# A change to a kernel

A Trainium2 kernel in Tile. Each change is traced through the code before it is run; then its result is given, and at the end why.

## The inputs

From the reference program:

~~~python
D_MODEL = 1024
BATCH = 1
SEQ = 4096
DEPTH = 1
DEC_BATCH = 8
DEC_SEQ = 8
PAST_LEN = 4096
PAGE_SIZE = 128
HEAD_DIM = 64
ATTN_HEADS = D_MODEL // 128
KV_HEADS = max(1, ATTN_HEADS // 4)
Q_PER_KV = ATTN_HEADS // KV_HEADS
ATTN_DIM = ATTN_HEADS * HEAD_DIM
KV_DIM = KV_HEADS * HEAD_DIM
WINDOW = 128
ATTN_BLOCK = WINDOW
MEM_HEADS = 4
MEM_DIM = MEM_HEADS * HEAD_DIM
N_MEM = 256
CONV_DIM = D_MODEL - ATTN_DIM - MEM_DIM
CONV_W = 3
CONV_BUF = CONV_W - 1
MIX_DIM = CONV_DIM + ATTN_DIM + MEM_DIM
IN_DIM = 4 * CONV_DIM + 2 * ATTN_DIM + 2 * KV_DIM + 2 * MEM_DIM
RMS_EPS = 1e-6
kernel_name = "hymba_conv_swa_sink_memxattn_step"
_drawn_inputs = setup_inputs
def setup_inputs(seed: int = 0) -> dict:
    key = jax.random.key(seed)
    ks = jax.random.split(key, 20)
    f32 = jnp.float32
    nrm = lambda k, shp, sc: jax.random.normal(k, shp, f32) * sc
    return {
        "x_prompt": nrm(ks[0], (BATCH, SEQ, D_MODEL), 1.0),
        "x_sample": nrm(ks[1], (DEC_BATCH, DEC_SEQ, D_MODEL), 1.0),
        "mem_prompt": nrm(ks[2], (BATCH, N_MEM, D_MODEL), 1.0),
        "cache_win_k": nrm(ks[3], (DEPTH, DEC_BATCH, WINDOW, KV_HEADS, HEAD_DIM), 1.0),
        "cache_win_v": nrm(ks[4], (DEPTH, DEC_BATCH, WINDOW, KV_HEADS, HEAD_DIM), 1.0),
        "state_conv": nrm(ks[5], (DEPTH, DEC_BATCH, CONV_BUF, CONV_DIM), 1.0),
        "cache_mem_k": nrm(ks[6], (DEPTH, DEC_BATCH, N_MEM, MEM_HEADS, HEAD_DIM), 1.0),
        "cache_mem_v": nrm(ks[7], (DEPTH, DEC_BATCH, N_MEM, MEM_HEADS, HEAD_DIM), 1.0),
        "norm_pre": 1.0 + nrm(ks[8], (DEPTH, D_MODEL), 0.05),
        "norm_post": 1.0 + nrm(ks[9], (DEPTH, D_MODEL), 0.05),
        "norm_mem": 1.0 + nrm(ks[10], (DEPTH, D_MODEL), 0.05),
        "w_in": nrm(ks[11], (DEPTH, D_MODEL, IN_DIM), D_MODEL ** -0.5),
        "conv_w": nrm(ks[12], (DEPTH, CONV_W, CONV_DIM), CONV_W ** -0.5),
        "attn_sinks": nrm(ks[13], (DEPTH, ATTN_HEADS), 0.5),
        "w_mem_kv": nrm(ks[14], (DEPTH, D_MODEL, 2 * MEM_DIM), D_MODEL ** -0.5),
        "w_out": nrm(ks[15], (DEPTH, MIX_DIM, D_MODEL), MIX_DIM ** -0.5),
    }
def setup_inputs(seed=0):
    import zlib
    import numpy as np
    out = dict(_drawn_inputs(seed))
    spreads = {}
    factors = {'attn_sinks': 8.0}
    for name, (base, spread) in spreads.items():
        noise = np.random.default_rng([zlib.crc32(name.encode()), seed]).standard_normal(out[name].shape)
        drawn = base * np.exp(spread * noise) if base else spread * noise
        out[name] = jnp.asarray(drawn.astype(out[name].dtype))
    for name, factor in factors.items():
        out[name] = (out[name] * factor).astype(out[name].dtype)
    return out
~~~

## The kernel

This version passes the check below. Parts that the changes do not touch are left out, as marked.

~~~python
from contextlib import ExitStack
import concourse.bass as bass
import concourse.tile as tile
from concourse import mybir
from concourse.masks import make_identity
from concourse._compat import with_exitstack
F32 = mybir.dt.float32
F32R = mybir.dt.float32r
U8 = mybir.dt.uint8
AF = mybir.ActivationFunctionType
ALU = mybir.AluOpType
AX = mybir.AxisListType
P = 128
D = 1024
KT = D // P
KH = KT // 2
HD = 64
NS = 64
NB = 8
NT = 4096 + NS
HW = 260
XR = 320
NBLK = NT // (2 * HW)
CT = 256
NCH = 4096 // CT
# ... lines 26 to 29 left out
NP_ = len(PRODUCTS)
PHASES = (((8, 9), (14, 15), (16, 17), (12, 13)), ((0, 1), (2, 3), (4, 5), (6, 7)), ((10, 11), (18, 19), (20, 21)))
PLAIN_BLOCKS = 2
# ... lines 33 to 35 left out
def hybrid_layer(ctx: ExitStack, tc: tile.TileContext, a: dict):
    nc = tc.nc
    TE, V, S, G, DMA = nc.tensor, nc.vector, nc.scalar, nc.gpsimd, nc.sync
    const = ctx.enter_context(tc.tile_pool(name="const", bufs=1))
    tiny = ctx.enter_context(tc.tile_pool(name="tiny", bufs=3))
# ... lines 41 to 48 left out
    diag = const.tile([P, 2 * HW], F32, name="mix_s")
# ... lines 50 to 57 left out
    wa = ctx.enter_context(tc.tile_pool(name="wa", bufs=3 * NP_))
# ... lines 59 to 64 left out
    hxp = pa.enter_context(tc.tile_pool(name="hx", bufs=4))
# ... lines 66 to 69 left out
    def z_pool(where, name, w=2):
        return where.enter_context(tc.tile_pool(name=name, bufs=1))
# ... lines 72 to 110 left out
    late = []
# ... lines 112 to 130 left out
    def w_split(w, raw):
        copy = S.copy(w[:, 0], raw)
# ... lines 133 to 135 left out
    def w_load(ph, qi, o, queue=DMA):
        pair = PHASES[ph][qi]
        raw = temp(f"wr{ph}_{qi}{o}")[:, :512]
# ... lines 139 to 157 left out
    sums_of = {}
# ... lines 159 to 167 left out
    def x_load(ph, b, o, parts=KH):
# ... lines 169 to 171 left out
        while g < g0 + HW:
            src, off, n = (a["xt0"], g, 320) if g < 320 else (a["xt"][(g - 320) // 384], (g - 320) % 384, 384)
# ... lines 174 to 226 left out
    def rows_product(b):
        acc = rows[b]
# ... lines 229 to 253 left out
        in_turn(V.tensor_tensor(x, x, rb.unsqueeze(1).to_broadcast([P, KH, HW]), op=ALU.mult))
# ... lines 255 to 273 left out
        V.tensor_tensor(lo, src, f(hi), op=ALU.subtract)
# ... lines 275 to 282 left out
    def evict(p, banks, z1, z2):
        c = banks[:, :, :HW]
        h = lambda z, half: z[:, :, half]
        add = lambda dst, other: V.tensor_tensor(dst, c, other, op=ALU.add)
# ... lines 287 to 314 left out
        V.tensor_tensor(lo, z, f(hi), op=ALU.subtract)
# ... lines 316 to 326 left out
        S.activation(th, z, AF.Tanh, scale=0.5)
        V.scalar_tensor_tensor(th, th, 1.0, z, op0=ALU.add, op1=ALU.mult)
# ... lines 329 to 337 left out
        S.activation(th, zg, AF.Tanh, scale=0.5)
        V.scalar_tensor_tensor(zg, th, 1.0, zg, op0=ALU.add, op1=ALU.mult)
    def finish_conv(b, ct, zc, zh, zg, zb):
# ... lines 341 to 344 left out
        V.scalar_tensor_tensor(zg, zb, 0.5, zg, op0=ALU.mult, op1=ALU.mult)
# ... lines 346 to 359 left out
        acc = temp(f"cacc{b}_{ct}")[:, :n]
# ... lines 361 to 398 left out
    steps = [(ph, b, p) for ph in range(3) for b in range(0 if ph else PLAIN_BLOCKS, NBLK) for p in range(NP_)]
# ... lines 400 to 430 left out
    def next_block(ph, b, p):
        nph, nb = (ph, b + 1) if b + 1 < NBLK else (ph + 1, 0)
        load = lambda o: lambda: x_of(nph, nb, o)
# ... lines 434 to 456 left out
    raw0, zz, pending, h0, kept = {}, {}, {}, {}, {}
# ... lines 458 to 469 left out
    def first_fill(o, q, raw=None):
# ... lines 471 to 496 left out
    def plain_jobs(b, s):
# ... lines 498 to 501 left out
        sums = lambda q, k: [lambda: first_sums(q, k)]
# ... lines 503 to 560 left out
    in_order.enter_context(tc.manual_schedule(engines={mybir.EngineType.PE, mybir.EngineType.DVE, mybir.EngineType.SP,
                                                       mybir.EngineType.Activation, mybir.EngineType.Pool}))
    x_of(0, 0, "B11", 2)
    first_w("A21")
    S.mul(tiny.tile([P, 8], F32, tag="mx", name="table"), mhalf, 1.0)
# ... lines 566 to 580 left out
    pending[0] = [*ends[:2], *z_rows(1, 0), *ends[2:]]
    ends = finish(0, 1, zz[1], 0)
    pending[1], pending[2] = ends[:3], ends[3:]
    pending[3] = [lambda: first_sums(3, 1), lambda: first_fills(3, "S4")]
# ... lines 585 to 587 left out
    third = {}
    def third_start():
# ... lines 590 to 602 left out
        third["pre"] = right.enter_context(tc.tile_pool(name="pre", bufs=1, side="right"))
        parts = [third["pre"].tile([P, 12, P], F32, tag="q", name=f"mparts{i}", bufs=2) for i in range(2)]
# ... lines 605 to 613 left out
        third[k] = xm, wm
# ... lines 615 to 620 left out
        tc.keep_in_program_order(S.activation(t, t, AF.Square, accum_out=mss[:, i : i + 1]))
# ... lines 622 to 625 left out
    def mem_product(k):
        if k == 0:
            third["acc"] = [third["ps"].tile([P, 512], F32, tag="m", name=f"mem_acc{m}") for m in range(2)]
# ... lines 629 to 636 left out
        V.tensor_tensor(wl, wm, f(wh), op=ALU.subtract)
# ... lines 638 to 647 left out
        third["keys"] = third["mem"].tile([P, 512], F32, tag="wm", name="mkeys").rearrange("p (m n) -> p m n", m=2)
        for m in range(2):
            for o, dst, n in ((third["keys"][:, m], "o_memk", 0), (third["mkv"][:, m], "o_memv", 256)):
                V.tensor_scalar(o, third["acc"][m][:, n : n + 256], mss[:, 2 * m : 2 * m + 1], None, op0=ALU.mult)
                store(a[dst][m * P : (m + 1) * P, :], o)
    def mem_keys():
        mk, keys = third["mk"], third["keys"]
# ... lines 655 to 658 left out
        for hh in range(2):
            src = t[hh * 64 : hh * 64 + 64].rearrange("p j m k -> p j (m k)")
# ... lines 661 to 665 left out
    def third_jobs(b, p):
        n = NP_ * (b - 1) + p
        jobs = []
        at = {4 * k // 3: k for k in range(KT)}
# ... lines 670 to 700 left out
        for left, right_, both in chunk.pairs():
# ... lines 702 to 727 left out
    def wo_load(j):
        h, k = divmod(j, KT)
        if 10 <= j < 14:
            if j % 2 == 0:
                third["raw"] = hxp.tile([P, KH, HW], F32, tag="hx", name=f"wor{j}").rearrange("p k n -> p (k n)")
# ... lines 733 to 750 left out
    def gains_load():
        third["gpost"] = wa.tile([P, 2, 512], F32, tag="w", name="gpost").rearrange("p a n -> p (a n)")
        DMA.dma_start(third["gpost"], a["gpost"].partition_broadcast(P))
    def input_projection():
        for i, (ph, b, p) in enumerate(steps):
# ... lines 756 to 787 left out
            if i > 0 and steps[i - 1][0] == 1 and steps[i - 1][1] == NBLK - 1:
                o = PRODUCTS[steps[i - 1][2]][0]
                for q in range(len(PHASES[2])):
                    load, fill = lambda q=q, o=o: next_load(2, q, o), lambda q=q, o=o: next_fill(2, q, o)
# ... lines 792 to 810 left out
            for q in quads:
                w = min(2, len(quads) - q // 2 * 2)
                if q % 2 == 0:
                    if p < 2:
                        zz[b][q // 2][1 - p] = z_tile(w, f"z{ph}_{b}_{q}_{1 - p}")
                    acc = accumulator(i, w, f"c{ph}_{b}_{q}_{p}")
# ... lines 817 to 835 left out
    chunks = {}
    def open_attention():
# ... lines 838 to 842 left out
        ps = {tag: ctx.enter_context(tc.tile_pool(name=f"ps{tag}", bufs=n, space=bass.MemoryType.PSUM))
              for tag, n in (("w", 2), ("x", 1), ("z", 2))}
        vp = ctx.enter_context(tc.tile_pool(name="vp", bufs=4, side="right"))
        yp = ctx.enter_context(tc.tile_pool(name="yp", bufs=2, side="right"))
        wt = att.enter_context(tc.tile_pool(name="wt", bufs=6))
        places = {tag: att.enter_context(tc.tile_pool(name=tag, bufs=1 if tag == "p" else 2)) for tag in ("sm", "p", "yn", "pt", "pv")}
        sums = {tag: att.enter_context(tc.tile_pool(name=tag, bufs=1)) for tag in ("s3", "s4", "sum")}
        bp = {"k": att.enter_context(tc.tile_pool(name="keys", bufs=1)), "vT": att.enter_context(tc.tile_pool(name="vT", bufs=1))}
        mixp = att.enter_context(tc.tile_pool(name="mixp", bufs=1))
        late = att.enter_context(tc.tile_pool(name="late", bufs=1))
# ... lines 853 to 869 left out
    def both_values(o, left, right):
        n = len(left)
        for i in range(n):
            for half, steps in enumerate((left, right)):
                v, p = steps[i]
                cs = slice(64 * half, 64 * half + 64)
                TE.matmul(o[cs], v[:, cs], p, start=i == 0, stop=i == n - 1, tile_position=(0, 64 * half))
    left = []
# ... lines 878 to 880 left out
    class Chunk:
# ... lines 882 to 887 left out
            self.vT = pool.tile([P, CT], F32, tag="vT", name=f"vT{self.c}")
            DMA.dma_start(self.vT, vd[:, self.ts])
        def load_all_keys(self):
            self.kst = third["pre"].tile([P, 4, P + CT], F32R, tag="k", name="kst0")
            G.memset(f(self.kst[:, :, 0:P]), 0.0)
            self.fill_keys(G, self.kst[:, :, P:], NS, CT)
        def fill_keys(self, queue, dst, t0, n):
            for kvh in range(2):
                for half in range(2):
                    src = qd[:, 0, kvh * 64 : kvh * 64 + 64, t0 : t0 + n].rearrange("a p n -> p a n")
# ... lines 898 to 904 left out
        def load_queries(self, i):
            self.q[i] = third["pre"].tile([P, 12, P], F32R, tag="q", name=f"q{self.c}_{i}", bufs=2)
            t = self.t0 + i * P
            heads = lambda part, j: qd[part, j : j + 2, :, t : t + P].rearrange("j (v d) n -> d j v n", v=2)
            for part in range(2):
                for n, (o, j) in enumerate(((0, 1), (4, 3), (8, 5))):
                    half = (n == 2) ^ part
                    dst, src = self.q[i][64 * half : 64 * half + 64, o : o + 4, :].rearrange("p (j v) n -> p j v n", v=2), heads(part, j)
# ... lines 913 to 916 left out
        def load_mix(self):
            if self.c % 2 == 0:
                self.mix = place.rearrange("p a k n -> p (a k n)")[:, : KT * CT].rearrange("p (k n) -> p k n", k=KT)
            else:
                self.mix = mixp.tile([P, KT, CT], F32, tag="mix", name=f"mix{self.c}")
# ... lines 922 to 997 left out
        def window_pair(self, i):
            steps = [[], []]
# ... lines 1000 to 1007 left out
        def band_values(self, i, steps, o, gated=True):
            o = o.rearrange("p a (h q) -> p a h q", h=4)
            for n in range(2):
                for kvh in range(2):
                    cs = slice(64 * kvh, 64 * kvh + 64)
# ... lines 1013 to 1015 left out
            for n in range(2):
                for kvh in range(2):
                    cs, rs = slice(64 * kvh, 64 * kvh + 64), slice(64 - 64 * n, 128 - 64 * n)
# ... lines 1019 to 1026 left out
        def window_unit(self, i, kvh, steps):
# ... lines 1028 to 1031 left out
            for half in range(2):
                s = psum("s", f"ws{b}_{kvh}_{half}") if self.c == 0 else ss[:, half]
                s3 = s.rearrange("p (h k) -> p h k", h=2)
# ... lines 1035 to 1068 left out
        def window_masks(self, b, kvh, t, steps):
# ... lines 1070 to 1073 left out
            if not first:
# ... lines 1075 to 1077 left out
                steps.append((self.vts[i], pv if self.c == 0 else pv.rearrange("p (h q) -> p h q", h=4)))
            G.affine_select(p3, p3, pattern=[[0, 4], [1, P]], compare_op=ALU.is_ge, fill=0.0, base=0, channel_multiplier=-1)
            steps.append((self.vts[i + 1], pt if self.c == 0 else p3))
        def window_scores(self, i):
# ... lines 1082 to 1087 left out
            for kvh, part in ((0, 0), (1, 0), (0, 1), (1, 1)):
                for _, col, bank in sorted(t for t in tasks if t[0] == kvh):
                    r = slice(64 * bank, 64 * bank + 64) if part else slice(0, P)
# ... lines 1091 to 1095 left out
        def window_probabilities(self, i):
            b, w = 2 * self.c + i, self.ws
            self.sms = [work([P, 4, P], "sm", f"sm{b}_{kvh}") for kvh in range(2)]
            for kvh, sm in enumerate(self.sms):
                s4, sm4 = w[kvh].rearrange("p a (h k) -> p a h k", h=2), sm.rearrange("p (a h) k -> p a h k", a=2)
                S.copy(sm4, s4[:, :, :, P : 2 * P])
                V.copy_predicated(sm4, third["wmask"].unsqueeze(1).to_broadcast([P, 2, 2, P]), s4[:, :, :, 0:P])
            dens = [self.window_exps(b, kvh, sm) for kvh, sm in enumerate(self.sms)]
            finish_block(True)
            for kvh, sm in enumerate(self.sms):
# ... lines 1106 to 1118 left out
        def memory_transposes(self, i):
# ... lines 1120 to 1125 left out
            S.copy(self.xp.rearrange("p j a n -> p j (a n)"), tx)
            self.pts = [p.rearrange("p a (h n) -> p a h n", h=2) for p in self.xps]
        def window_turns(self, i):
            b = 2 * self.c + i
            self.steps = [[], []]
# ... lines 1131 to 1134 left out
            for kvh in range(2):
                self.window_masks(b, kvh, tw[:, kvh], self.steps[kvh])
        def products(self, i):
            banks = two_banks("x", f"wo{self.c}_{i}")
            o = banks[:, :, :CT].rearrange("p a (h q) -> p a h q", h=4)
            for n in range(2):
                for kvh in range(2):
                    cs, rs = slice(64 * kvh, 64 * kvh + 64), slice(64 - 64 * n, 128 - 64 * n)
                    v, p3 = self.steps[kvh][n]
                    TE.matmul(o[cs, 1 - n], v[rs, cs], p3[rs, :, 64 - 64 * n : 128 - 64 * n], start=True, stop=False,
                              tile_position=(64 - 64 * n, 64 * kvh))
            for n in range(2):
                for kvh in range(2):
                    cs = slice(64 * kvh, 64 * kvh + 64)
                    v, p3 = self.steps[kvh][n]
                    TE.matmul(o[cs, n], v[:, cs], p3[:, :, 64 * n : 64 * n + 64], start=False, stop=True,
# ... lines 1151 to 1156 left out
        def gates(self, i, banks):
            self.band_gate(i, banks[:, :, :CT].rearrange("p a (h q) -> p a h q", h=4))
            gate = self.mix[:, 2:4, i * P : i * P + P]
            V.tensor_tensor(gate, gate, banks[:, 0, CT:].rearrange("p (j n) -> p j n", j=2), op=ALU.mult)
    def half_load(h):
        c, i = divmod(h, 2)
        if c < NCH:
            if i == 0:
                chunks[c] = Chunk(c)
            keys = [lambda: chunks[c].load_keys(i)] + ([chunks[c].load_values] if i == 0 else [])
            queries = lambda: chunks[c].load_queries(i)
            for fn in (queries, *keys) if c == 2 else (*keys, queries):
                fn()
    def transpose_to(dst, srcs, name):
# ... lines 1171 to 1175 left out
        S.copy(dst, t[: srcs[0][1], :off])
    def sample_tokens():
        zs, lo = third["zs"], work([P, 4, P], "sm", "zs_lo").rearrange("p a n -> p (a n)")[:, : 7 * NS].rearrange("p (a n) -> p a n", n=NS)
        cols = lambda x: x[:, :, :NS].rearrange("j p n -> p j n")
        for part, (q, k, m) in enumerate(((zs[:, 0:4], zs[:, 4:5], zs[:, 10:12]), (lo[:, 0:4], lo[:, 4:5], lo[:, 5:7]))):
            for dst, j0, j1 in ((q, 3, 7), (k, 0, 1), (m, 1, 3)):
                DMA.dma_start(dst, cols(f(qd[part, j0:j1])))
        DMA.dma_start(zs[:, 5], vd[:, :NS])
        DMA.dma_start(zs[:, 6:10], cols(md[4:8]))
        DMA.dma_start(zs[:, 12:14], cols(md[2:4]))
        V.tensor_tensor(zs[:, 0:5], zs[:, 0:5], lo[:, 0:5], op=ALU.add)
        V.tensor_tensor(zs[:, 10:12], zs[:, 10:12], lo[:, 5:7], op=ALU.add)
    def sample_mem(bh):
        zs, nb = third["zs"], NB // 2
        km = [third["pre"].tile([P, 12, P], F32, tag="q", name=f"skm{bh}{j}", bufs=2).rearrange("p a n -> p (a n)")[:, : nb * CT]
# ... lines 1191 to 1193 left out
        p, on, pt = first[:, 0], first[:, 1], second[:, 0]
        qb = second[:, 1].rearrange("p (j b c) -> p j b c", j=2, b=nb)
        vm = place.rearrange("p a k n -> p (a k n)")[:, : KT * CT].rearrange("p (a b n) -> p a b n", a=2, b=nb)
        bs = slice(nb * bh, nb * bh + nb)
# ... lines 1198 to 1200 left out
        G.memset(qb, 0.0)
        for j in range(2):
            for hh in range(2):
                r = slice(hh * 64, hh * 64 + 64)
                G.tensor_copy(qb[r, j, :, (2 * j + hh) * 8 : (2 * j + hh) * 8 + 8],
# ... lines 1206 to 1214 left out
        V.tensor_scalar(nm[:, 0:1], mx[:, 0:1], -SCALE, None, op0=ALU.mult)
        S.activation(p, s, AF.Exp, bias=nm[:, 0:1], scale=SCALE, accum_out=den[:, 0:1])
        V.reciprocal(rd[:, 0:1], den[:, 0:1])
        V.tensor_scalar(p, p, rd[:, 0:1], None, op0=ALU.mult)
# ... lines 1219 to 1228 left out
        S.copy(on, o)
# ... lines 1230 to 1234 left out
        for j in range(2):
            for hh in range(2):
                r = slice(hh * 64, hh * 64 + 64)
                c0 = (2 * j + hh) * 8
                V.scalar_tensor_tensor(mix_s[r, 2 + j, :].rearrange("p (b t) -> p b t", b=NB)[:, bs], t4[r, j, :, c0 : c0 + 8],
                                       0.5, zs[r, 12 + j, :].rearrange("p (b t) -> p b t", b=NB)[:, bs],
                                       op0=ALU.mult, op1=ALU.mult)
        yield
    def sample_window():
        zs = third["zs"]
        keys = third["pre"].tile([P, 4, P + CT], F32, tag="k", name="skc").rearrange("p a n -> p (a n)")
        kc = keys[:, : NB * P].rearrange("p (b k) -> p b k", b=NB)
        qb = keys[:, NB * P :].rearrange("p (b c) -> p b c", b=NB)
        DMA.dma_start(kc, a["cwk"])
        raw = third["pre"].tile([P, 12, P], F32, tag="q", name="smaskf", bufs=2).rearrange("p a n -> p (a n)")[:, : 4 * 192]
        DMA.dma_start(raw, a["smask"].rearrange("p a n -> p (a n)"))
        scol = third["scol"]
        msk = bp["vT"].tile([P, 4 * CT], U8, tag="vT", name="smask")[:, : 4 * 192].rearrange("p (a n) -> p a n", a=4)
        G.memset(qb, 0.0)
        for j in range(4):
            for kvh in range(2):
                r = slice(kvh * 64, kvh * 64 + 64)
                c0 = (kvh * 4 + j) * 8
                G.tensor_copy(qb[r, :, c0 : c0 + 8], zs[r, j, :].rearrange("p (b t) -> p b t", b=NB))
        G.tensor_copy(msk, raw.rearrange("p (a n) -> p a n", a=4))
        tc.keep_in_program_order(V.tensor_scalar(scol[:, 1:2], scol[:, 0:1], -1.0, None, op0=ALU.mult))
        yield
        vc = bp["k"].tile([P, 4, CT], F32, tag="k", name="svc").rearrange("p a n -> p (a n)").rearrange("p (b k) -> p b k", b=NB)
        DMA.dma_start(vc, a["cwv"])
        vn = vp.tile([P, P], F32, tag="v", name="svn")[:64]
        transpose_to(vn, [(zs[:, 5, :], 64)], "svnt")
        sms = [work([P, 4, P], "sm", f"ssm{half}").rearrange("p a n -> p (a n)")[:, : 2 * 192] for half in range(2)]
        sms = [t.rearrange("p (a n) -> p a n", a=2) for t in sms]
        sm = [sms[i // 2][:, i % 2] for i in range(4)]
        both = []
        for half in range(2):
            s = psum("s", f"sws{half}")
            s3 = s.rearrange("p (h k) -> p h k", h=2)
            both.append(s3)
            for i in range(2):
                pr = 2 * half + i
                for b2 in range(2):
                    tc.keep_in_program_order(TE.matmul(s3[b2 * 64 : b2 * 64 + 64, i, 0:P], qb[:, 2 * pr + b2, :], kc[:, 2 * pr + b2, :],
                                                       start=True, stop=True, tile_position=(0, 64 * b2)))
        for half, s3 in enumerate(both):
            for i in range(2):
                pr = 2 * half + i
                tc.keep_in_program_order(TE.matmul(s3[:, i, P:192], qb[:, 2 * pr : 2 * pr + 2, :].rearrange("p b c -> p (b c)"),
                                                   zs[:, 4, :], start=True, stop=True))
            S.copy(sms[half], s3[:, :, 0:192])
        mx = tiny.tile([P, 4], F32, tag="mx", name="swmx")
        for half in range(2):
            V.copy_predicated(sms[half], msk[:, 2 * half : 2 * half + 2], third["negs"][:, :, 0:1].to_broadcast([P, 2, 192]))
            V.tensor_reduce(mx[:, 2 * half : 2 * half + 2], sms[half], axis=AX.X, op=ALU.max)
        nm = tiny.tile([P, 4], F32, tag="nm", name="swnm")
        V.tensor_scalar(nm, mx, -SCALE, scol[:, 1:2], op0=ALU.mult, op1=ALU.min)
        es = tiny.tile([P, 4], F32, tag="es", name="swes")
        S.activation(es, nm, AF.Exp, bias=scol[:, 0:1])
# ... lines 1293 to 1295 left out
        V.tensor_tensor(den, den, es, op=ALU.add)
        rd = tiny.tile([P, 4], F32, tag="rd", name="swrd")
        V.reciprocal(rd, den)
        for i in range(4):
            V.tensor_scalar(sm[i], sm[i], rd[:, i : i + 1], None, op0=ALU.mult)
# ... lines 1301 to 1313 left out
        for j in range(4):
            for kvh in range(2):
                r = slice(kvh * 64, kvh * 64 + 64)
                c0 = (kvh * 4 + j) * 8
                V.scalar_tensor_tensor(mix_s[r, 4 + j, :].rearrange("p (b t) -> p b t", b=NB), o3[r, :, c0 : c0 + 8], 0.5,
                                       zs[r, 6 + j, :].rearrange("p (b t) -> p b t", b=NB), op0=ALU.mult, op1=ALU.mult)
        tc.keep_in_program_order(DMA.dma_start(a["o_kn"], zs[:, 4:6, :]))
        tc.keep_in_program_order(DMA.dma_start(a["o_kc"], a["cwk_nat"]))
        tc.keep_in_program_order(DMA.dma_start(a["o_vc"], a["cwv_nat"]))
        yield
    class Block:
        def __init__(self, b):
            self.b, self.m = b, NS if b == 32 else P
        def load(self):
            b, m = self.b, self.m
            if b == 32:
                self.xr = wa.tile([P, 2, 512], F32, tag="w", name="xr32").rearrange("p a n -> p (a n)")
            else:
                self.xr = yp.tile([P, D], F32, tag="xr", name=f"xr{b}")
            DMA.dma_start(self.xr[:m], a["x_s"] if b == 32 else a["x_p"][b * P : (b + 1) * P, :])
        def split(self):
            parts = lambda n: wa.tile([P, 2, 512], F32R, tag="w", name=n).rearrange("p a (b n) -> p (a b) n", n=P)
            b = self.b
            if b == 32:
                both = mixp.tile([P, KT, CT], F32R, tag="mix", name="mh_s")
                hi, plus = both[:, :, :P], both[:, 0:2, P:]
                raw = sums["sum"].tile([P, 512], F32, tag="sum", name="sum_s")[:, : 2 * NS].rearrange("p (a n) -> p a n", a=2)
                G.tensor_tensor(raw, mix_s[:, 0:2], mix_s[:, 2:4], op=ALU.add)
                for h, src in ((hi, mix_s), (plus, raw)):
                    S.copy(h[:, :, 0:NS], src)
                    V.tensor_tensor(h[:, :, NS:P], src, f(h[:, :, 0:NS]), op=ALU.subtract)
                own = [hi[:, k] for k in range(KT)]
# ... lines 1346 to 1350 left out
            src = chunks[b // 2].mix[:, :, (b % 2) * P : (b % 2) * P + P]
            hi, lo = parts(f"mh{b}"), parts(f"ml{b}")
            S.copy(hi, src)
            V.tensor_tensor(lo, src, f(hi), op=ALU.subtract)
            self.hl = [hi, lo]
        def run(self, starts):
# ... lines 1357 to 1360 left out
            for p in range(2):
                cs = slice(512 * p, 512 * p + 512)
                acc = psum("z", f"y{b}_{p}")
                for k in range(KT):
                    starts.get((p, k), lambda: None)()
                    if m < P:
                        l, w = self.terms[p][k]
                        for r in range(2):
                            TE.matmul(acc, l, w[:, r], start=k + r == 0, stop=k + r == KT)
# ... lines 1370 to 1372 left out
                    for i, (l, r) in enumerate(((0, 0), (1, 0), (0, 1))):
                        TE.matmul(acc, self.hl[l][:, k], wo[k][p][:, r], start=k + i == 0, stop=k + i == KT + 1)
                if m < P:
                    S.copy(yn[:m, cs], acc[m : 2 * m])
                    V.tensor_tensor(acc[:m], acc[:m], yn[:m, cs], op=ALU.add)
                V.tensor_tensor(yn[:m, cs], acc[:m], gpost[:m, cs], op=ALU.mult)
                S.activation(acc[:m], acc[:m], AF.Square, scale=float(D) ** -0.5, accum_out=st[:m, p : p + 1])
            self.factor(st)
            left.append(lambda queued: self.finish(yn, st, dst, queued))
        def factor(self, st, p=1):
            m = self.m
            V.tensor_scalar(st[:m, 3:4], st[:m, 0:1], st[:m, p : p + 1], EPS, op0=ALU.add, op1=ALU.add)
            G.tensor_tensor(st[:m, 3:4], st[:m, 3:4], mhalf[:m, 0:1], op=ALU.pow)
        def finish(self, yn, st, dst, queued, last=False):
            m = self.m
            for cs in (slice(0, 512), slice(512, D)) if last else (slice(0, D),):
                x = V.scalar_tensor_tensor(self.xr[:m, cs], yn[:m, cs], st[:m, 3:4], self.xr[:m, cs], op0=ALU.mult, op1=ALU.add)
                if queued:
                    tc.keep_in_program_order(x)
                DMA.dma_start(dst[:, cs], self.xr[:m, cs])
    class Pair:
        def __init__(self, c):
            self.c = c
        def parts(self, name):
# ... lines 1397 to 1404 stand in the diff
            self.a11, self.a22 = t[:, :, 0:2], t[:, :, 2:4]
            self.lows(self.a22, self.mix(slice(0, 2), 1))
            self.lows(self.a11, self.mix(slice(2, 4), 0))
        def sums_of(self, raw, t, *terms):
            raw = raw[:, : t.shape[2] * P].rearrange("p (b n) -> p b n", n=P)
            n = t.shape[2] // len(terms)
            for i, (x, y, op) in enumerate(terms):
                G.tensor_tensor(raw[:, n * i : n * i + n], x, y, op=op)
            self.lows(t, raw)
        def row_sums(self):
            t = self.parts("pr")
            self.rows = [t[:, :, 0:2], t[:, :, 2:4]]
            raw = sums["sum"].tile([P, 512], F32, tag="sum", name=f"sum{self.c}")
# ... lines 1418 to 1424 stand in the diff
        def column_differences(self):
            t = self.parts("pc")
            self.down = [t[:, :, 2:4], t[:, :, 0:2]]
            self.sums_of(self.y[1][:, 512:], t, (self.mix(slice(0, 4), 1), self.mix(slice(0, 4), 0), ALU.subtract))
        def load(self):
            self.blocks = [Block(2 * self.c + n) for n in range(2)]
            self.w = [None, None]
            for b in self.blocks:
                b.load()
        def run(self, starts, sample=lambda: None):
            c, last = self.c, self.c == NCH - 1
            t, at = third["wt"], [0]
            b11, b22 = [wo[2 + k][0] for k in range(2)], [wo[k][1] for k in range(2)]
            y = self.y = [work([P, D], "yn", f"yn{c}_{n}") for n in range(2)]
            st = [tiny.tile([P, 4], F32, tag="ms", name=f"yst{c}_{n}") for n in range(2)]
            left_, right_ = slice(0, 512), slice(512, D)
            s3, s4 = (sums[tag].tile([P, 512], F32, tag=tag, name=f"{tag}_{c}") for tag in ("s3", "s4"))
            def product(acc, a, ws, new, cs=left_):
                for k, w in enumerate(ws):
                    if cs.start == 0:
                        starts.get(at[0], lambda: None)()
                        at[0] += 1
                    for i, (l, r) in enumerate(((0, 0), (1, 0), (0, 1))):
                        first = new and k + i == 0
                        TE.matmul(acc, a[:, l, k], w[:, r, cs], start=first, stop=k == len(ws) - 1 and i == 2, skip_group_check=not new)
            def square(n, p, src, junk):
# ... lines 1451 to 1458 stand in the diff
                square(n, p, y[n][:, cs], junk)
                self.blocks[n].factor(st[n])
                G.tensor_tensor(y[n][:, cs], y[n][:, cs], gpost[:, cs], op=ALU.mult)
            def ends(n):
                b = self.blocks[n]
                left.append(lambda queued: b.finish(y[n], st[n], a["o_yp"][b.b * P : (b.b + 1) * P, :], queued, last and n == 1))
            plain = lambda col, ks: [wo[k][col] for k in ks]
            c12, c21 = psum("z", f"y{c}_c12"), psum("z", f"y{c}_c21")
            product(c12, self.a11, t["T3"], True)
            S.copy(s3, c12)
            product(c21, self.a22, t["T4"], True)
# ... lines 1470 to 1480 stand in the diff
            c11 = psum("z", f"y{c}_c11")
            product(c11, self.diagonal, t["T1"], True)
            V.tensor_tensor(y[1][:, right_], s3, c11, op=ALU.add)
            product(c21, self.w[1][:, :, 2:4], plain(0, (6, 7)), False)
            done(1, 0, c21)
            product(c11, self.down[1], t["T7"], False)
            product(c11, self.w[0], plain(0, range(4, 8)), False)
            added(0, 0, c11, y[0][:, left_], s4)
            ends(0)
            if not last:
                c22 = psum("z", f"y{c}_c22")
                product(c22, self.down[0], t["T6"], True)
                product(c22, self.w[1], plain(1, range(4, 8)), False)
                added(1, 1, c22, y[1][:, right_], s4)
                ends(1)
                return
            finish_block()
            sample()
            for p in range(2):
                cs = slice(256 * p, 256 * p + 256)
                c22 = psum("z", f"y{c}_c22_{p}")[:, :256]
                product(c22, self.down[0], t["T6"], True, cs)
                product(c22, self.w[1], plain(1, range(4, 8)), False, cs)
                half = slice(512 + 256 * p, 768 + 256 * p)
                V.tensor_tensor(y[1][:, half], c22, y[1][:, half], op=ALU.add)
                square(1, 1 + p, y[1][:, half], s4[:, cs])
                if p == 0:
                    V.tensor_tensor(st[1][:, 0:1], st[1][:, 0:1], st[1][:, 1:2], op=ALU.add)
                else:
                    self.blocks[1].factor(st[1], 2)
                (V if p else G).tensor_tensor(y[1][:, half], y[1][:, half], gpost[:, half], op=ALU.mult)
# ... lines 1512 to 1515 left out
    def weight_raws(i, o, k):
        x, y = {"T1": ((2, 0), (0, 1)), "T3": ((2, 1), (0, 1)), "T4": ((0, 0), (2, 0)), "T6": ((2, 0), (2, 1)), "T7": ((0, 0), (0, 1))}[o]
        if i % 2:
            raw = sums["sum"].tile([P, 512], F32, tag="sum", name=f"wsum{o}{k}"), third["zs"].rearrange("p a n -> p (a n)")[:, :512]
        else:
            raw = [sums[tag].tile([P, 512], F32, tag=tag, name=f"w{tag}{o}{k}") for tag in ("s3", "s4")]
        raws_of[o, k] = raw
        for r, (kk, h) in zip(raw, (x, y)):
            DMA.dma_start(r, a["w_out"][kk + k][:, 512 * h : 512 * h + 512])
    def weight_sum(o, k):
        t = wt.tile([P, 2, 512], F32R, tag="w", name=f"wt{o}{k}")
        x, y = raws_of.pop((o, k))
        tc.keep_in_program_order(V.tensor_tensor(x, x, y, op=ALU.subtract if o in ("T3", "T4") else ALU.add))
        if o == "T7":
            tc.keep_in_program_order(S.mul(t[:, 0], x, -1.0))
            V.scalar_tensor_tensor(t[:, 1], x, -1.0, f(t[:, 0]), op0=ALU.mult, op1=ALU.subtract)
        else:
            tc.keep_in_program_order(S.copy(t[:, 0], x))
            V.tensor_tensor(t[:, 1], x, f(t[:, 0]), op=ALU.subtract)
# ... lines 1535 to 1544 left out
    pairs = {c: Pair(c) for c in range(PLAIN_PAIRS, NCH)}
# ... lines 1546 to 1548 left out
    chunks[1].load_mix()
    half_load(3)
    blocks[0].load()
    blocks[1].load()
    gpost = third["gpost"]
    def first_half(h):
        c, i = divmod(h, 2)
        before = (chunks[(h - 1) // 2], (h - 1) % 2) if 2 < h <= 2 * NCH else None
        if before:
            before[0].memory_transposes(before[1])
        if c < NCH:
            chunks[c].window_scores(i)
# ... lines 1561 to 1564 left out
        if c < NCH:
            chunks[c].window_probabilities(i)
        if before and not soon:
            before[0].gates(before[1], banks)
        if i == 0 and 1 < c < NCH:
            chunks[c].load_mix()
    def memory_half(h):
        c, i = divmod(h, 2)
        if c < NCH:
            chunks[c].memory_scores(i)
    def second_half(h):
        c, i = divmod(h, 2)
        if c < NCH:
            if i == 0:
                chunks[c].values(chunks[c - 1].vts[2])
            chunks[c].window_turns(i)
            half_load(h + 2)
            if i == 0:
                t = two_banks("w", f"vtp{c}")[:, 0].rearrange("p (a n) -> p a n", a=4)
                for n in range(2):
                    TE.transpose(t[:, n], chunks[c].vT[:, n * P : n * P + P], ident)
# ... lines 1586 to 1594 stand in the diff
    for h, n in first_at.items():
        at(n, lambda h=h: first_half(h))
    for h, n in second_at.items():
        at(n, lambda h=h: second_half(h))
    for h, n in memory_at.items():
        at(n, lambda h=h: memory_half(h))
    for i in range(2 * PLAIN_PAIRS - 1):
        at(max(16 * i, first_at.get(i + 2, 0) + 2), lambda i=i: blocks[i + 1].split())
    for i in range(10):
        o, k = ("T7", "T6", "T3", "T4", "T1")[i // 2], i % 2
        at(2 + 8 * i, lambda i=i, o=o, k=k: weight_raws(i, o, k))
        at(16 + 8 * i, lambda o=o, k=k: weight_sum(o, k))
    for k in range(2):
        at(32 * PLAIN_PAIRS - 12 + 2 * k, lambda k=k: weight_load("T7", k))
        at(32 * PLAIN_PAIRS - 3 + k, lambda k=k: weight_load("T6", k))
    for c, p in pairs.items():
        e = start_of(c)
# ... lines 1612 to 1620 stand in the diff
    def starts_of(n0, n):
        return {e: lambda now=now: [fn() for fn in now] for e in range(n) if (now := what.get(n0 + e))}
    def run(i):
        if i + 2 < len(blocks):
            blocks[i + 2].load()
        blocks[i].run({divmod(e, 8): fn for e, fn in starts_of(16 * i, 16).items()})
    stages = [sample_mem(0), sample_mem(1), sample_window()]
    sample_at = {}
    for i, quarters in enumerate(((10, 12, 13, 14, 15), (15, 17, 19, 20, 22), (6, 11, 13, 15))):
        for n in quarters:
            sample_at.setdefault(n, []).append(stages[i])
    quarter = [0]
    def late():
        if quarter[0] == 0:
            sample_tokens()
        for stage in sample_at.get(quarter[0], ()):
            next(stage, None)
        quarter[0] += 1
    turn = ExitStack()
    turn.enter_context(tc.manual_schedule(engines={mybir.EngineType.PE}))
    for i in range(2 * PLAIN_PAIRS):
        run(i)
    TAIL = NCH - 3
    sampled = Block(32)
    at(start_of(NCH - 1) + 10, sampled.load)
    for c, p in pairs.items():
        if c >= TAIL:
            for e in (9, 11, 16, 18, 24, 26) if c == TAIL else (1, 3, 9, 11, 16, 18, 24, 26) if c < NCH - 1 else (1, 3, 6, 8, 10, 12, 14, 16, 18):
                at(start_of(c) + e, late)
        if c == TAIL:
            turn.close()
        def sample():
            for stage in stages:
                for _ in stage:
                    pass
            sampled.split()
            sampled.run({})
            finish_block()
        p.run(starts_of(start_of(c), 30), sample)
    finish_block()
    att.close()
_OUTS = {
    "o_yp": (4096, 1024), "o_ys": (64, 1024), "o_memk": (256, 256), "o_memv": (256, 256),
    "o_convp": (2, 128, 2), "o_convs": (2, 128, 8, 2), "o_kp": (128, 128), "o_vp": (128, 128),
    "o_kn": (128, 2, 64), "o_kc": (8, 120 * 128), "o_vc": (8, 120 * 128),
}
def _layout(np, i):
# ... lines 1668 to 1695 left out
    o["gpost"] = i["norm_post"][0]
# ... lines 1697 to 1717 left out
    return {k_: np.ascontiguousarray(v_) for k_, v_ in o.items()}
def kernel(**inputs):
# ... lines 1720 to 1724 left out
    lay = _layout(_np, {k: _np.asarray(v) for k, v in inputs.items()})
    nc = _bacc.Bacc("TRN2", target_bir_lowering=False, num_devices=1)
    arrays, args = {}, {}
    for name, arr in lay.items():
        arrays[f"in_{name}"] = arr
        args[name] = nc.dram_tensor(f"in_{name}", arr.shape, _mybir.dt.from_np(arr.dtype), kind="ExternalInput").ap()
    for name, shape in _OUTS.items():
# ... lines 1732 to 1741 left out
    return (
        g["o_yp"].reshape(1, 4096, 1024),
        g["o_ys"].reshape(8, 8, 1024),
        g["o_kp"].T.reshape(1, 1, 128, 2, 64).copy(),
        g["o_vp"].T.reshape(1, 1, 128, 2, 64).copy(),
        g["o_convp"].transpose(2, 0, 1).reshape(1, 1, 2, 256).copy(),
# ... lines 1748 to 1751 left out
        g["o_convs"].transpose(2, 3, 0, 1).reshape(1, 8, 2, 256).copy(),
    )
~~~

## The check

Each version is built for the chip and then run in the instruction-level simulator with its race detector on. The run must end, and the outputs must be finite and agree with the reference within bounds. A version can fail by a data race, a semaphore race, a deadlock, NaN or inf, wrong values, a read of memory that it has not written, or a refusal by the build. The simulator fills memory that was never written with NaN and refuses most reads of bytes that still belong to an earlier tile. Tile gives a tile its slot at its first write; tiles of one tag take their slots in the order in which the code first writes them, while other ready work may be reordered; a deadlock over slots is found when the kernel is built.

## Change 1, to the kernel above

~~~diff
--- before.py
+++ after.py
@@ -1397,8 +1397,10 @@
             return wa.tile([P, 2, 512], F32R, tag="w", name=f"{name}{self.c}").rearrange("p a (b n) -> p a b n", n=P)
         def mix(self, ks, n):
             return chunks[self.c].mix[:, ks, n * P : n * P + P]
-        def lows(self, t, src):
-            S.copy(t[:, 0], src)
+        def lows(self, t, src, pinned=False):
+            copy = S.copy(t[:, 0], src)
+            if pinned:
+                tc.keep_in_program_order(copy)
             return V.tensor_tensor(t[:, 1], src, f(t[:, 0]), op=ALU.subtract)
         def plain_parts(self):
             t = self.parts("pa")
@@ -1418,7 +1420,7 @@
             self.sums_of(raw, t, *((self.mix(slice(2, 4), n), self.mix(slice(0, 2), n), ALU.add) for n in range(2)))
         def window_parts(self, n):
             t = self.w[n] = self.parts(f"pw{n}_")
-            tc.keep_in_program_order(self.lows(t, self.mix(slice(4, 8), n)))
+            tc.keep_in_program_order(self.lows(t, self.mix(slice(4, 8), n), True))
         def diagonal_sum(self):
             self.diagonal = self.parts("pd")[:, :, 0:2]
             self.sums_of(self.y[0][:, 512:], self.diagonal, (self.mix(slice(2, 4), 0), self.mix(slice(0, 2), 1), ALU.add))
@@ -1451,8 +1453,9 @@
                 S.activation(junk, src, AF.Square, scale=float(D) ** -0.5, accum_out=st[n][:, p : p + 1])
             def done(n, p, acc):
                 cs = (left_, right_)[p]
-                V.tensor_tensor(y[n][:, cs], acc, gpost[:, cs], op=ALU.mult)
-                square(n, p, acc, acc)
+                S.copy(y[n][:, cs], acc)
+                square(n, p, y[n][:, cs], s4)
+                V.tensor_tensor(y[n][:, cs], y[n][:, cs], gpost[:, cs], op=ALU.mult)
             def added(n, p, acc, s, junk, cs=None):
                 cs = cs or (left_, right_)[p]
                 V.tensor_tensor(y[n][:, cs], acc, s, op=ALU.add)
@@ -1470,11 +1473,11 @@
             S.copy(s4, c21)
             product(c12, self.rows[0], b22, False)
             less = sums["sum"].tile([P, 512], F32, tag="sum", name=f"less{c}")
-            V.tensor_tensor(less, s3, c12, op=ALU.subtract)
+            tc.keep_in_program_order(V.tensor_tensor(less, s3, c12, op=ALU.subtract))
             G.tensor_tensor(y[0][:, left_], less, s4, op=ALU.add)
             product(c21, self.rows[1], b11, False)
-            V.tensor_tensor(s4, s4, c21, op=ALU.subtract)
-            G.tensor_tensor(s3, s3, s4, op=ALU.add)
+            tc.keep_in_program_order(V.tensor_tensor(y[1][:, left_], s4, c21, op=ALU.subtract))
+            G.tensor_tensor(s3, s3, y[1][:, left_], op=ALU.add)
             product(c12, self.w[0], plain(1, range(4, 8)), False)
             done(0, 1, c12)
             product(c21, self.w[1], plain(0, (4, 5)), False)
@@ -1586,9 +1589,10 @@
                 for n in range(2):
                     S.mul(chunks[c].vts[1 + n], t[:, n], 0.5)
     first_at = {2: 4, 3: 20, 4: 34, 5: 48, 6: 62, 7: 76, 8: 89}
-    first_at |= {h: start_of((h - 3) // 2) + 6 + 15 * ((h - 3) % 2) for h in range(9, 2 * NCH + 1)}
-    memory_at = {h: n + (7 if h == 2 else 5) for h, n in first_at.items()}
-    second_at = {h: n + (12 if h == 2 else 9 if h > 9 and h % 2 == 0 else 8) for h, n in first_at.items()}
+    turn_of = lambda odd, even: {h: start_of((h - 3) // 2) + (odd if h % 2 else even) for h in range(9, 2 * NCH + 1)}
+    memory_at = {h: n + (7 if h == 2 else 5) for h, n in first_at.items()} | turn_of(16, 27)
+    second_at = {h: n + (12 if h == 2 else 8) for h, n in first_at.items()} | turn_of(18, 32)
+    first_at |= turn_of(12, 24)
     what = {}
     def at(n, fn):
         what.setdefault(n, []).append(fn)
@@ -1612,9 +1616,10 @@
         at(e - 10, p.plain_parts)
         at(e - 3, p.row_sums)
         at(e, lambda p=p: (p.window_parts(0), left.pop(0)(True) if len(left) > 1 else None))
-        at(e + 2, lambda p=p: p.window_parts(1))
-        at(e + 4, p.diagonal_sum)
-        at(e + 8, p.column_differences)
+        at(e + 3, lambda p=p: p.window_parts(1))
+        at(e + 8, lambda: left.pop(0)(True) if left else None)
+        at(e + 9, p.diagonal_sum)
+        at(e + 11, p.column_differences)
         at(start_of(c - 1) + 6, p.load)
         if c == NCH - 1:
             at(e + 4, finish_block)
~~~

### Trace

**Step 1. The diff, hunk by hunk.**
- `lows` gains `pinned`. When it is set, the ScalarE copy into `t[:, 0]` goes through `tc.keep_in_program_order`.
- `window_parts` passes `True`, so copy and subtract of `pw0_`/`pw1_` are both pinned. These are `wa` tiles, tag "w".
- `done` copies the PSUM accumulator to `y[n][:, cs]`, squares that with junk to `s4`, and multiplies by `gpost` in place.
- `run` pins the subtract into `less`. The second subtract now writes `y[1][:, left_]`, not `s4`, and is pinned. The GpSimd add reads `y[1][:, left_]`.
- The turns of `first_half`, `memory_half` and `second_half` for h >= 9 move to 12/24, 16/27 and 18/32 past the start of a pair.
- `window_parts(1)` moves from e+2 to e+3, `diagonal_sum` from e+4 to e+9, and `column_differences` from e+8 to e+11. A pop of `left` is added at e+8.

**Step 2. The counter inside `run`.** `starts.get(at[0], ...)` is called before each k of a product with `cs.start == 0`.
- T3 takes 0-1, T4 2-3, `rows[0]` 4-5, and `rows[1]` with `b11` 6-7.
- `c12` with `w[0]` takes 8-11, and `c21` with (4, 5) takes 12-13.
- T1 takes 14-15, `c21` with (6, 7) 16-17, T7 18-19, `c11` with `w[0]` 20-23, T6 24-25, and the last product 26-29.

A job at e+8 is therefore emitted after everything that follows product 7, and the new `y[1][:, left_]` subtract is among those.

**Step 3. Does `s4` lose a value that is still needed?** `done(0, 1, c12)` now overwrites it with squares. Its last value readers are `G.tensor_tensor(y[0][:, left_], less, s4, ...)` and the pinned `s4 - c21`, both earlier in the code. `added(0, 0, c11, y[0][:, left_], s4)` passes `s4` as `junk`, since the parameters are `(n, p, acc, s, junk)`. The values stand, and Tile orders the write after the reads.

**Step 4. Does the temporary in `y[1][:, left_]` survive until it is read?** `G.tensor_tensor(s3, s3, y[1][:, left_], op=ALU.add)` reads it. `done(1, 0, c21)` overwrites that half only after product 17. The arithmetic is unchanged. Each VectorE subtract has one PSUM input, `c12` or `c21`, which the Trainium skill's PSUM page allows (at most one tensor input from PSUM). The GpSimd add has SBUF operands only.

**Step 5. Do the moved parts arrive before use?** `w[1]` is made at 3 and first used at 12. `diagonal` is made at 9 and used at 14. `down` is made at 11 and used at 18. The raw in `y[0][:, 512:]` is written at 9, before `done(0, 1, c12)` after product 11. The raw in `y[1][:, 512:]` is written at 11, before `s3 + c11` after product 15. These hold.

**Step 6. Which write is now the first to the tile `y{c}_1`?** `y` comes from `work([P, D], "yn", ...)`, and `places` gives tag "yn" `bufs=2`. `work` itself is left out; its tag argument matches `places`. The slot is taken at the first write.
- Before: `column_differences` at e+8 wrote `self.y[1][:, 512:]`; the old second subtract wrote `s4`.
- After: `tc.keep_in_program_order(V.tensor_tensor(y[1][:, left_], s4, c21, ...))`, after product 7 and before the jobs of e+8.

The first write has moved ahead of job 8. The question is whether the two older "yn" tiles are released by then.

**Step 7. When is the previous `y[1]` released?** Its last reader is `b.finish(y[n], ...)`, queued on `left` by `ends(1)` after product 29. `finish` reads `yn` in `V.scalar_tensor_tensor(self.xr..., yn..., ...)`, pinned when `queued`. Until that entry is popped and run, the slot is held.

Pops, middle pair c with predecessor c-1:
- `ends(0)` of c-1 is pushed after product 23. At 24 `first_half` runs the even turn, and `window_probabilities` calls `finish_block(True)`, which takes that entry. The body of `finish_block` is left out; whether it takes one or all, only this one is there.
- `ends(1)` of c-1 is pushed after 29.
- At e of pair c, `left.pop(0)(True) if len(left) > 1 else None` sees length 1 and pops nothing.
- The next pop is `at(e + 8, lambda: left.pop(0)(True) if left else None)`. The window turns, which formerly came at e+6, now come at e+12.

So `ends(1)` of c-1 is emitted at e+8, after the pinned subtract.

**Step 8. The first pair by hand.** The definition of `PLAIN_PAIRS` is left out. The h = 9 entry uses `start_of(3)` and the table for h = 8 ends at 89, which fits three plain pairs, a start at 96. Blocks push at 16, 32, 48, 64, 80, 96. `finish_block(True)` comes at 4, 20, 34, 48, 62, 76, 89. Block 4 is popped by 89, and block 5 stays in `left` with length 1 at 96. Lines 1357 to 1360, with the block's `yn`, are left out; if it shares the tag, the picture is the same. If not, the second Strassen pair meets it by step 7.

**Step 9. Can the scheduler step round it?** `y{c}_0` takes the one free slot by the add after product 5. `y{c}_1` needs the slot of `y{c-1}_1`. Its first write is pinned on VectorE. The `finish` that frees that slot is also VectorE, called with `True` and so pinned, and stands later in the code. The write waits for a release that needs `finish`, and `finish` may not go before the write. Had `finish` been unpinned, reordering could have resolved it. `finish` is named in `keep_in_program_order`, so the cycle closes, and it is met when slots are given out in the build.

**Step 10. The remaining places.**
- `wa`: `pd` at 9 follows the release of `pa` after product 3. `pc` at 11 follows that of `pr` after 7. In the last pair `sampled.load` at 10 now comes ahead of `pc`, which may then wait for `diagonal` after 15. The copy of `pc` is not pinned, so other ScalarE work can pass it; no certain fault.
- `done` now releases its bank by one ScalarE copy, whose readers are ordered by Tile.
- The last pair has `at(e + 4, finish_block)`, which would release in time there, but earlier pairs have no such job.

**Step 11. Weighing.** Values, operand rules and data order hold on the printed lines. The one fault found is the cycle over the "yn" slots: the pinned subtract into `y[1][:, left_]` precedes the pinned `finish` of the previous pair's `y[1]` that must free its slot. It recurs in the steady state and does not depend on timing. The forecast is a deadlock found when the kernel is built; the remaining doubt is the exact force of `keep_in_program_order`.

Verdict before the run: it deadlocks (chance of passing: 17 in 100).

### Result

The version deadlocked.

~~~text
DeadlockException: Deadlock detected!
Tile xr7_13121 (needed by I-13122, InstDMACopy from kernel.py::1333) is waiting for a slot of tag 'xr' of pool 'yp' (bufs=2); all of that tag's slots are held by xr5_12696, xr6_13119.
Tile yn3_1_13517 (needed by I-13603, InstTensorTensor from kernel.py::1479) is waiting for a slot of tag 'yn' of pool 'yn' (bufs=2); all of that tag's slots are held by yn3_0_13516, yn5_13252.
Tile q5_1_13794 (needed by I-13795, InstDMACopy from kernel.py::914) is waiting for a slot of tag 'q' of pool 'pre' (bufs=2); all of that tag's slots are held by q4_1_13327, q5_0_13558.
Tile mix5_13917 (needed by I-13918, InstDMACopy from kernel.py::922) is waiting for a slot of tag 'mix' of pool 'mixp' (bufs=1); all of that tag's slots are held by mix3_13000.
Tile kst6_0_14019 (needed by I-14020, InstDMACopy from kernel.py::899) is waiting for a slot of tag 'k' of pool 'pre' (bufs=1); all of that tag's slots are held by kst5_0_13551.
Tile vT7_14487 (needed by I-14488, InstDMACopy from kernel.py::889) is waiting for a slot of tag 'vT' of pool 'pre' (bufs=1); all of that tag's slots are held by vT5_13556.
Tile vT8_14951 (needed by I-14952, InstDMACopy from kernel.py::889) is waiting for a slot of tag 'vT' of pool 'vT' (bufs=1); all of that tag's slots are held by vT6_14024.
Tile kst6_1_14253 (needed by I-14254, InstDMACopy from kernel.py::899) is waiting for a slot of tag 'k' of pool 'keys' (bufs=1); all of that tag's slots are held by kst5_1_13789.
If the tiles on a line above must be live at the same time, raise bufs= for their tag or give some of them another tag.
  line 1738, in kernel: with _tile.TileContext(nc) as tc:
~~~

## Trying a fix

Steps 6 to 9 found this fault, step 8 its first instance: yn3_1, first written at kernel.py::1479, waits while yn3_0 and yn5 hold both slots. The pop added at e + 8 must come before that pinned subtract; e + 6 restores the old pop's place.

~~~diff
--- before.py
+++ after.py
@@ -1618,5 +1618,5 @@
         at(e, lambda p=p: (p.window_parts(0), left.pop(0)(True) if len(left) > 1 else None))
         at(e + 3, lambda p=p: p.window_parts(1))
-        at(e + 8, lambda: left.pop(0)(True) if left else None)
+        at(e + 6, lambda: left.pop(0)(True) if left else None)
         at(e + 9, p.diagonal_sum)
         at(e + 11, p.column_differences)
~~~

Job 6 is emitted before product 6, so the pinned finish precedes the subtract after product 7, in the first Strassen pair and in later ones. The last pair already empties the list at e + 4. The other waits in the message should follow from this stall. Remaining risk lies in the moved window turns and, in the last pair, xr32 taking a slot before pc; neither shows a certain cycle, so a pass is likely. Chance of passing: 82 in 100.

The patched version passed the check.

The run confirms the cause and the one-line patch for the simulator; the patched version was not run on a chip. The patch cures the fault. It gives up two products of delay before the pinned `finish`, nothing else of the change. Dropping the guard `len(left) > 1` at e would likely serve too, but that was not run. The forecast's "already empties the list at e + 4" rests on the left-out body of `finish_block`.

## Why change 1 failed

The rule comes from the check: a tile takes its slot at its first write. A write that needs a slot must therefore stand behind the pinned instruction on the same engine that frees it, where that pin keeps the two in the written order.

In the kernel before the change, the second subtract wrote `s4`. The first write of `y[1]` was in `column_differences` at e+8, and `first_half` at e+6 had by then called `finish_block(True)` through `window_probabilities`.

On a chip. The build stops while the instructions are being ordered, so no program exists and nothing reaches a chip.

The trace in hindsight. Steps 6 to 9 decided it and hold: the first write of `y{c}_1` moved ahead of job 8, the guarded pop at e leaves one entry, and both instructions are pinned.

Step 8 rested on left-out lines for `PLAIN_PAIRS` and the block's `yn`. The message bears both readings out: the waiting tile belongs to the first Strassen pair, and block 5's tile shares the tag. Steps 6 and 7 rested on the unseen bodies of `work` and `finish_block`; the holders in the message agree with them.

Step 11's recurrence in later pairs was not shown by itself, since the build stopped at the first one. Step 10's doubt over `sampled.load` ahead of `pc` was left open by the failing run; the patched version keeps that order and passes.

To carry over. When a change redirects a temporary into a tile from a tag with few slots, or moves the job that drains deferred work, find the tile's new first write and check that the deferred reader holding the old slot is emitted before it, above all if both are pinned on one engine.
